# A change to a kernel

A Trainium2 kernel in raw Bass. Each change is traced through the code before it is run; then its result is given, and at the end why.

## The inputs

From the reference program:

~~~python
D_MODEL = 1024
BATCH = 1
SEQ = 256
DEPTH = 2
CHUNK = 64
N_A_LAYERS = DEPTH // 2
N_B_LAYERS = DEPTH - N_A_LAYERS
EPS = 1e-6
MA_HEADS = 8
MA_QK = 64
MA_V = D_MODEL // MA_HEADS
MA_CONV = 4
MA_QK_COLS = 2 * MA_HEADS * MA_QK
MA_PROJ = MA_QK_COLS + 2 * D_MODEL + 2 * MA_HEADS
SB_HEADS = 16
SB_DIM = D_MODEL // SB_HEADS
SB_BLOCK = 128
PEER_HEADS = 8
PEER_NKEYS = 128
PEER_EXPERTS = PEER_NKEYS * PEER_NKEYS
PEER_QDIM = 256
PEER_TOPK = 16
PEER_BLOCK = 128
N_EVEN = (DEPTH + 1) // 2
N_ODD = DEPTH // 2
DIFF_HEADS = 4
DIFF_QK_DIM = 64
DIFF_V_DIM = 2 * DIFF_QK_DIM
ATTN_Q_BLOCK = 128
MOBA_HEADS = 4
MOBA_HEAD_DIM = 128
MOBA_BLOCK = 256
MOBA_TOPK = 3
MOBA_Q_CHUNK = 64
DIFF_QK_W = DIFF_HEADS * 2 * DIFF_QK_DIM
DIFF_V_W = DIFF_HEADS * DIFF_V_DIM
MOBA_W = MOBA_HEADS * MOBA_HEAD_DIM
HY_IN_W = 2 * DIFF_QK_W + DIFF_V_W + 3 * MOBA_W
HY_MIX_W = DIFF_V_W + MOBA_W
GLA_HEADS = 4
GLA_K_W = D_MODEL // 2
GLA_V_W = D_MODEL
GLA_DK = GLA_K_W // GLA_HEADS
LN_EPS = 1e-5
def setup_inputs(seed=0):
    out = dict(first_inputs(seed))
    for name, value in second_inputs(seed + 1).items():
        if name != "x":
            out[name + "_2"] = value
    return out
def setup_inputs(seed=0):
    import zlib
    import numpy as np
    out = dict(_drawn_inputs(seed))
    spreads = {}
    factors = {'ada_b': 3.009,
     'norm_mix_g': 5.918,
     'norm_ffn_g': 4.028,
     'ma_hnorm_g': 7.322,
     'kv_ada_b': 8.0,
     'kv_norm_g': 7.892,
     'k_norm_g': 8.0,
     'sb_q_norm_g': 8.0,
     'diff_lambda_2': 2.998,
     'diff_subln_2': 30.19,
     'gla_b_gate_2': 8.0,
     'gla_norm_2': 26.594}
    for name, (base, spread) in spreads.items():
        noise = np.random.default_rng([zlib.crc32(name.encode()), seed]).standard_normal(out[name].shape)
        drawn = base * np.exp(spread * noise) if base else spread * noise
        out[name] = jnp.asarray(drawn.astype(out[name].dtype))
    for name, factor in factors.items():
        out[name] = (out[name] * factor).astype(out[name].dtype)
    return out
~~~

## The kernel

This version passes the check below. Parts that the changes do not touch are left out, as marked.

~~~python
import math
import numpy as np
import concourse.bass as bass
from concourse import mybir
from concourse.alu_op_type import AluOpType as ALU
from contextlib import ExitStack
D = 1024
T = 256
TB = T // 128
RING = 4
SPLITS = 3
EPS = 1e-6
# ... lines 13 to 22 left out
FIRST = {}
POS, ADA_POS, KINDS, BOUNDS = [], [], [], []
for _name, _pattern, _n in SEGMENTS:
    FIRST[_name] = len(POS)
# ... lines 27 to 30 left out
ADA_ROWS = len(ADA_POS) // 8
SPLIT_TURNS = (0, 1, 2, 4, 5, 6, 7, 8)
NORMS = {"mix0": (0, 0, 1), "ffn0": (1, 3, 4), "kv": (2, 8, 9), "mix1": (3, 6, 7), "ffn1": (4, 11, 12)}
LN_TURNS = {6: 0, 7: 1, 8: 2}
# ... lines 35 to 49 left out
def build(nc, io, out):
# ... lines 51 to 57 left out
    with ctx:
        def sem(name):
            return ctx.enter_context(nc.semaphore(name))
        def sbuf(name, shape, dtype=fp32):
            return ctx.enter_context(nc.sbuf_tensor(name, shape, dtype))
        ring = sbuf("weight_ring", [128, RING, D])
        x = sbuf("x", [128, TB, D])
        ident = sbuf("ident", [128, 128])
        iota = sbuf("iota", [128, 128])
        stat = sbuf("stat", [128, 256])
        wsplit = sbuf("weight_split", [128, SPLITS, 2, D], fp32r)
        hTsplit = sbuf("hT_split", [128, 2, 8, T], fp32r)
        hidden = sbuf("hidden_split", [128, 3, 2, T], fp32r)
        mods = sbuf("mods", [128, ADA_ROWS, 8])
# ... lines 72 to 79 stand in the diff
        tok = arena[:, 3 * D:5 * D].rearrange("p (a n) -> p a n", a=TB)
        COMMON = 5 * D
        normed_low = arena[:, 0:2 * D].rearrange("p (c t) -> p c t", t=T)
        normed_tok = arena[:, 3 * D:5 * D].rearrange("p (c t) -> p c t", t=T)
        HIGH, REST = 0, 1
# ... lines 85 to 107 left out
        after_dve = Chain(dve, "dve_step_done")
# ... lines 109 to 114 left out
        mods_in = sem("mods_in")
# ... lines 116 to 134 left out
        turned = sem("turned")
        turned_out = sem("turned_out")
        high_ready = sem("weight_high_ready")
        split_ready = sem("weight_split_ready")
        x_split_ready = sem("hT_split_ready")
# ... lines 140 to 146 left out
        def passes(out_, stationary, moving, start, stop):
            order = ((HIGH, HIGH), (HIGH, REST), (REST, HIGH))
            for n, (s_part, m_part) in enumerate(order):
                mm = pe.matmul(out_, stationary(s_part), moving(m_part), start=start and n == 0, stop=stop and n == 2,
                               skip_group_check=True)
            return mm
        def refilled(eng, n):
            pos = POS[n - 1] + RING
            eng.wait_ge(tile_full[slot(pos)], full(pos))
        def high(n, i=0, step=1):
            d = stride(POS, n, step, 2) if not isinstance(i, int) else 0
            act.wait_ge(tile_full[slot(POS[n])], i * (16 * d // RING) + full(POS[n]))
            if n >= SPLITS:
                act.wait_ge(tiles_used, i * step + (n - SPLITS + 1))
            act.activation(wsplit[:, n % SPLITS, HIGH, :], ring[:, slot(POS[n]), :], ACT.Copy).then_inc(high_ready, 1)
# ... lines 162 to 164 left out
        def rest(eng, n, i=0, step=1):
            eng.wait_ge(high_ready, i * step + (n + 1))
            w = wsplit[:, n % SPLITS]
            eng.tensor_tensor(w[:, REST, :], ring[:, slot(POS[n]), :], w[:, HIGH, :].bitcast(fp32), ALU.subtract).then_inc(split_ready, 1)
        def rests_pool(n0, count):
            if n0:
                pool.wait_ge(split_ready, n0)
                refilled(pool, n0)
# ... lines 173 to 180 stand in the diff
                    pe.wait_ge(split_ready, n0 + c + 1)
                w = wsplit[:, (n0 + c) % SPLITS]
                for b in range(TB) if tb is None else (tb,):
                    for half in range(2):
                        mm = passes(ps[:, bank + 2 * b + half, :], lambda part: rows_of(part, c)[:, b * 128:(b + 1) * 128],
                                    lambda part: w[:, part, half * 512:(half + 1) * 512], c == 0, c == 7)
# ... lines 187 to 202 left out
        def lin_cols(n, dst, i=0, step=1, turn=None, split=None):
            pe.wait_ge(split_ready, i * step + (n + 1))
# ... lines 205 to 211 left out
        def gate_w(part):
            return hidden[:, 0, part, 0:128].rearrange("p (c g) -> p c g", c=8)
        def gate_w_act(src):
            act.activation(gate_w(HIGH), src, ACT.Copy).then_inc(gate_w_high, 1)
        def gate_w_dve(n, src):
            dve.wait_ge(gate_w_high, n + 1)
            dve.tensor_tensor(gate_w(REST), src, gate_w(HIGH).bitcast(fp32), ALU.subtract).then_inc(gate_w_ready, 1)
# ... lines 219 to 226 stand in the diff
        def turn_pe(n, src):
            for g in range(4):
                tb, cg = divmod(g, 2)
                if cg == 0 and n in X_TURNS:
                    pe.wait_ge(x_ready if tb else x_half, X_TURNS[n])
                elif cg == 0:
                    pe.wait_ge(src_ready, src_count(n) + tb + 1)
                if g == 0 and n >= 1:
# ... lines 235 to 254 stand in the diff
            for g in range(4):
                tb, cg = divmod(g, 2)
                if cg == 0:
                    hold_pe(between if tb else ahead, bank if tb else ahead_bank)
                if cg == 0 and n in X_TURNS:
                    pe.wait_ge(x_ready if tb else x_half, X_TURNS[n])
                elif cg == 0 and n != 3:
                    pe.wait_ge(src_ready, src_count(n) + tb + 1)
                if g == 0 and n >= 1:
                    pe.wait_ge(turned_out, 4 * n)
                for q in range(4):
                    c = 4 * cg + q
# ... lines 267 to 297 stand in the diff
        var = stat[:, 2:4]
        std = stat[:, 4:6]
        rstd = stat[:, 6:8]
        def sqrt_table_act():
            act.activation(stat[:, 8:9], ident[:, 0:1], ACT.Sqrt)
        def rms_act(k, n0=None):
# ... lines 304 to 307 left out
            def root(tb):
                act.wait_ge(rms_var, 2 * k + tb + 1)
                act.activation(std[:, tb:tb + 1], var[:, tb:tb + 1], ACT.Sqrt).then_inc(rms_std, 1)
# ... lines 311 to 330 left out
        def rows_done(k, tb, done_tiles):
            if tb:
                dve.wait_ge(tiles_used, done_tiles)
# ... lines 334 to 340 left out
        def residual_dve(k, gate_k, gate, done_tiles, n0, rms=None, bank=0):
# ... lines 342 to 347 left out
            rows_done(k, 1, done_tiles)
            after_dve(gated_dve(1, gate, bank))
            if rms is not None:
                rms_var_dve(rms, 0)
            add_dve(1)
            if rms is not None:
# ... lines 354 to 368 stand in the diff
            rows_done(4 + k, tb, done_tiles)
            y = ps[:, bank + 2 * tb:bank + 2 * tb + 2, :].rearrange("p a b -> p (a b)")
# ... lines 371 to 377 left out
            after_dve(dve.reciprocal(rstd[:, tb:tb + 1], std[:, tb:tb + 1]))
        def ln_unit_dve(k, tb):
# ... lines 380 to 393 stand in the diff
            dve.wait_ge(rows_in, 16 * 2 * (k + 1))
# ... lines 395 to 424 left out
        def mod_sum_pe(row, acc, bank, i=0):
# ... lines 426 to 431 left out
        def mod_out_dve(row, bank, i=0):
# ... lines 433 to 435 left out
        def scale_dve(norm):
            k, _, scale = NORMS[norm]
# ... lines 438 to 440 left out
        def gate_spread_pe(k, bank):
            row = GATE_ROW[k]
            pe.wait_ge(mod_ready, row + 1)
            for c in range(8):
                mm = pe.matmul(ps[:, bank + c // 4, (c % 4) * 128:(c % 4 + 1) * 128], mods[:, row, c:c + 1].broadcast_to([128, 128]), ident[:],
                               start=True, stop=True)
            mm.then_inc(gate_spread, 1)
        def gate_act(k, bank, dst):
            act.wait_ge(gate_spread, k + 1)
            act.activation(dst, ps[:, bank:bank + 2, :].rearrange("p a b -> p (a b)"), ACT.Copy).then_inc(gate_ready, 1)
# ... lines 451 to 453 left out
        def dense_pe(n0, n, jbefore, turn_n):
# ... lines 455 to 476 left out
            def turn(i, first):
# ... lines 478 to 516 left out
        def dense_dve(n0, n, jbefore, pbefore, factor):
# ... lines 518 to 532 left out
            def step(j, p1, p2, i, wait, ps_=None):
# ... lines 534 to 554 left out
        ml_wg, ml_bif, ml_conv_w = ml(8, 16), ml(2, parts=8), ml(8, 4)
# ... lines 556 to 558 left out
        ml_i, ml_f, ml_lnf, ml_F, ml_u, ml_M, ml_sum, ml_nm = (ml(T, parts=8) for _ in range(8))
# ... lines 560 to 569 left out
        ml_par, ml_gates, ml_fabs, ml_exp, ml_ln, ml_M_r, ml_msum, ml_nm_ready, ml_M_out, ml_M_in = (sem("mlstm_" + s) for s in (
# ... lines 571 to 578 left out
        ML_T = FIRST["mlstm"]
        ML_O = FIRST["mlstm_out"]
        QK_BANK = (4, 5, 0, 1, 2, 3, 4, 5)
        def mlstm_pool():
# ... lines 583 to 585 left out
            for dst, src in ((ml_wg, io["ml_wg"]), (ml_bif, io["ml_bif"]), (ml_conv_w, io["ml_conv_w"]), (ml_mask, io["ml_mask"]),
                             (ml_sel, io["ml_sel"]), (ml_pick, io["ml_pick"]), (ml_hnorm, io["ml_hnorm"])):
                pool.dma_start(dst, src).then_inc(ml_par, 16)
            rests_pool(ML_T, 3)
            pool.wait_ge(ml_M_r, 1)
            pool.dma_start(ml_rows.rearrange("(h t) -> h t", t=T), ml_M).then_inc(ml_M_out, 16)
            for n in range(ML_T + 3, ML_T + 5):
# ... lines 593 to 614 stand in the diff
            pe.wait_ge(ml_conv, 6)
            def scores(h):
# ... lines 617 to 688 left out
        def mlstm_act():
# ... lines 690 to 703 left out
            def silu(c):
# ... lines 705 to 708 left out
                else:
                    act.wait_ge(ml_ones_set, 1)
                    for odd in range(2):
                        p = slice(64 * odd, 64 * odd + 64)
                        step = act.activation(ml_keys[p, 2 * (c - 4) + odd, :], y[p], ACT.Silu)
# ... lines 714 to 726 left out
            def decay(h):
# ... lines 728 to 730 left out
                for at, src, lo, tb in ((0, ml_arg, 0, 0), (128, ml_Mb, 128, 0), (T, ml_arg, 128, 1)):
                    step = act.activation(ml_e[:, h % 2, at:at + 128], src[:, h, lo:lo + 128], ACT.Exp, scale=-1.0, bias=ml_cols[:, tb, h:h + 1])
# ... lines 733 to 750 left out
            for h in range(8):
# ... lines 752 to 757 left out
                act.activation(ml_th[:, h % 2], ps[:, 6 + h % 2, 0:T], ACT.Tanh, scale=0.5).then_inc(ml_th_r, 1)
# ... lines 759 to 773 left out
        def mlstm_dve():
# ... lines 775 to 783 left out
            dve.wait_ge(mods_in, 16 * 3)
# ... lines 785 to 787 left out
            norm_turn_dve(0, normed_low)
            dve.wait_ge(ml_par, 16 * 7)
# ... lines 790 to 797 stand in the diff
            after_dve(dve.scalar_tensor_tensor(out=ml_f, in0=ml_f, scalar=0.0, in1=ml_lnf, op0=ALU.min, op1=ALU.subtract))
            after_dve(dve.tensor_tensor_scan(ml_F, ml_one, ml_f, 0.0, ALU.mult, ALU.add))
            after_dve(dve.tensor_tensor(ml_u, ml_i, ml_F, ALU.subtract))
# ... lines 801 to 803 left out
            for c in range(8):
                dve.wait_ge(ml_tap, c + 1)
                y, raw = ml_y[:, c % 2, :], ps[:, QK_BANK[c], 0:T]
                for tap in range(1, 4):
                    last = dve.scalar_tensor_tensor(out=y[:, tap:T], in0=raw[:, 0:T - tap], scalar=ml_conv_w[:, c, 3 - tap:4 - tap],
                                                    in1=y[:, tap:T], op0=ALU.mult, op1=ALU.add)
# ... lines 810 to 819 stand in the diff
                dve.wait_ge(ml_sc, h + 1)
                dve.wait_ge(ml_e_r, h + 1)
# ... lines 822 to 850 left out
            def out_rest(h):
                dve.wait_ge(ml_xh, h + 1)
                dve.tensor_tensor(mlstm_out(REST, h), ml_x[:, h % 2], mlstm_out(HIGH, h).bitcast(fp32), ALU.subtract).then_inc(ml_out, 1)
            def two_out(h):
                out(h)
                out(h + 1)
# ... lines 857 to 862 stand in the diff
            weigh(0)
            rest(dve, ML_T + 16)
            for a in (24, 25):
                ada_dve(a, ml_acc[:, 1])
            rest(dve, ML_T + 17)
# ... lines 868 to 915 left out
        STEP, ACT_J = 4, 2
# ... lines 917 to 1113 left out
        def peer_dve(l, turn):
# ... lines 1115 to 1187 left out
            def places_i(q):
                if q >= 2:
                    dve.wait_ge(pr_built, STEPS * l + q - 1)
                for a in range(STEP):
                    t = STEP * q + a
                    step = dve.tensor_scalar(pr_ohi[:, q % 2, a, :], iota[:], pr_cols[:, 0, t:t + 1], pr_cols[:, 2, t:t + 1], ALU.is_equal, ALU.mult)
# ... lines 1194 to 1255 left out
        sb_gate = sb(D)
# ... lines 1257 to 1262 left out
        def sb_params_pool():
            pool.wait_ge(x_ready, 2)
            for dst, src in ((sb_pairs, io["sb_pairs"]), (sb_mask, io["sb_mask"]), (sb_g, io["sb_gains"])):
                pool.dma_start(dst, src).then_inc(sb_par, 16)
            pool.memset(sb_f, 1.0).then_inc(sb_ones, 1)
        def sb_pe():
# ... lines 1269 to 1274 left out
            def q_sums(c):
# ... lines 1276 to 1278 left out
                for tb in range(TB):
                    at = 16 * tb + 2 * c
                    mm = pe.matmul(ps[:, 2, at:at + 2], sb_sq[:, c % 2, tb * 128:(tb + 1) * 128], sb_head, start=True, stop=True)
                mm.then_inc(sb_sums, 1)
            for c in range(8):
                if c >= 2:
                    pe.wait_ge(sb_raw, c - 1)
                lin_cols(SB_T + c, ps[:, c % 2, 0:T], turn=None if c else 2)
# ... lines 1287 to 1298 stand in the diff
            for c in range(8):
                if c >= 2:
                    pe.wait_ge(sb_q_r, c - 1)
                lin_cols(FIRST["sb_q"] + c, ps[:, c % 2, 0:T], split=None if c else sb_hq)
# ... lines 1303 to 1345 left out
        def sb_act():
# ... lines 1347 to 1355 left out
            def k_std(c):
# ... lines 1357 to 1359 left out
                act.activation(sb_std[:, c % 2], ps[:, 2 + c % 2, 0:T], ACT.Sqrt, bias=sb_gg[:, 1:2]).then_inc(sb_std_r, 1)
            sqrt_table_act()
            act.wait_ge(sb_gg_r, 1)
            for c in range(8):
                act.wait_ge(tiles_used, SB_T + c + 1)
                square(c, c % 2)
                act.activation(sb_kT[:, c, :], ps[:, c % 2, 0:T], ACT.Copy).then_inc(sb_raw, 1)
# ... lines 1367 to 1376 stand in the diff
            for c in range(6):
                more_high()
            act.wait_ge(tiles_used, FIRST["sb_v"] + 8)
            for tb in range(TB):
                rows_ = ps[:, 4 + 2 * tb:6 + 2 * tb, :].rearrange("p a (c h d) -> p (a c) h d", h=2, d=64)
                for odd in range(2):
                    step = act.activation(sb_v[:, tb, :, odd, 64 * odd:64 * odd + 64], rows_[:, :, odd, :], ACT.Copy)
                step.then_inc(sb_v_r, 1)
            for c in range(8):
                act.wait_ge(tiles_used, FIRST["sb_q"] + c + 1)
                square(8 + c, c % 2)
                act.activation(sb_qT[:, c, :], ps[:, c % 2, 0:T], ACT.Copy).then_inc(sb_q_r, 1)
# ... lines 1389 to 1394 left out
            def rests(h):
# ... lines 1396 to 1398 left out
                for tb in range(TB):
                    lo, hi = (0, 128) if tb == 0 else (128, 384)
                    step = act.activation(sb_f[:, h % 2, lo + tb:hi + tb], ps[:, 3 - h % 2, lo:hi], ACT.Sigmoid, scale=sb_rq[:, 1, 16 * tb + h:16 * tb + h + 1])
                step.then_inc(sb_f_r, 1)
            def turned_out_(h):
# ... lines 1404 to 1406 left out
                act.activation(sb_aT[:, h % 2], ps[:, 6 + h % 2, 0:384], ACT.Copy).then_inc(sb_t_r, 1)
# ... lines 1408 to 1420 left out
        def sb_dve():
# ... lines 1422 to 1426 left out
            for c in range(8):
# ... lines 1428 to 1431 left out
                for odd in range(2):
                    p = slice(64 * odd, 64 * odd + 64)
                    step = dve.scalar_tensor_tensor(out=sb_keys[p, 2 * c + odd, :], in0=sb_kT[p, c, :], scalar=sb_gg[p, 0:1], in1=r[p], op0=ALU.mult, op1=ALU.mult)
# ... lines 1435 to 1443 left out
            for odd in range(2):
                step = dve.memset(sb_v[:, :, :, odd, 64 - 64 * odd:128 - 64 * odd].rearrange("p a c d -> p (a c) d"), 0.0)
# ... lines 1446 to 1485 left out
        HY_T = FIRST["hy"]
# ... lines 1487 to 1617 left out
        SPREAD_AT = ((2, 0), (2, T), (3, 0), (2, 0))
        def hy_act():
# ... lines 1620 to 1629 left out
            def soft(u):
                kind, h, n = UNITS[u]
                scale = 64 ** -0.5 if kind == "d" else 128 ** -0.5
# ... lines 1633 to 1662 left out
            def root(j, n):
                act.wait_ge(ml_var_r, 2 + j + n)
                act.activation(hy_stat[:, 1, 2 * j:2 * j + 2 * n], hy_stat[:, 0, 2 * j:2 * j + 2 * n], ACT.Sqrt).then_inc(ml_std_r, 1)
# ... lines 1666 to 1670 left out
            for tb in range(TB):
                act.activation(hy_v[:, tb], ps[:, 2 * tb:2 * tb + 2, :].rearrange("p a b -> p (a b)"), ACT.Copy).then_inc(hy_vr, 1)
# ... lines 1673 to 1693 left out
            high(HY_O + 5)
            root(3, 1)
            scaled_high(2)
            outs(7)
# ... lines 1698 to 1704 stand in the diff
            after_dve(dve.memset(hy_dk, 0.0))
            dve.wait_ge(hy_par, 16 * 5)
# ... lines 1707 to 1713 left out
            def rotated(u):
# ... lines 1715 to 1717 left out
                first = dve.tensor_tensor(hy_t[:, 0], hy_x[:, u % 2], cos, ALU.mult)
# ... lines 1719 to 1732 left out
            def maxima(u):
                kind, h, n = UNITS[u]
                scale = 64 ** -0.5 if kind == "d" else 128 ** -0.5
# ... lines 1736 to 1768 left out
            def variance(j):
                bank, at = ((7, 0), (7, 0), (3, 384), (1, 0))[j]
# ... lines 1771 to 1775 left out
            def scaled(j):
                bank, at = SPREAD_AT[j]
# ... lines 1778 to 1819 left out
            unscaled_rest(7)
# ... lines 1821 to 1827 stand in the diff
            else:
                pool.wait_ge(x_ready, 4)
            for r, name in enumerate(("ln_mix_g", "ln_mix_b") if k % 2 == 0 else ("ln_ffn_g", "ln_ffn_b")):
                pool.dma_start(dst[:, r, :], io[name][k // 2, :].partition_broadcast(128)).then_inc(rows_in, 16)
        def mlp_pe(n, turn):
# ... lines 1833 to 1850 stand in the diff
        gl_low = gl(T, parts=16)
# ... lines 1852 to 1857 stand in the diff
        gl_p = gl(2, 4, 128)
        gl_sq = gl(4, 2 * T)
        gl_stat = gl(3, 8)
        (gl_par, gl_one_set, gl_low_d, gl_low_r, gl_gd, gl_abs, gl_ln, gl_cols, gl_vr, gl_dec, gl_zeroed, gl_e, gl_qk_r, gl_att, gl_masked, gl_off, gl_p_r,
# ... lines 1862 to 1865 left out
        GL_T = FIRST["gla"]
# ... lines 1867 to 1873 left out
        def gla_zero_pool():
            for lvl in range(GLA_LEVELS):
                for n, dst in enumerate((gl_qd, gl_kd)[:2 if lvl < GLA_LEVELS - 1 else 1]):
                    pool.wait_ge(tiles_used, FIRST["mlp0"] + 6 + 6 * lvl + 3 * n)
                    pool.memset(dst[:, lvl], 0.0).then_inc(gl_zeroed, 1)
        def gla_pool():
            pool.memset(gl_one, 1.0).then_inc(gl_one_set, 1)
            for dst, src in ((gl_wl, io["gla_low"]), (gl_wu, io["gla_up"]), (gl_bg, io["gla_bg"]), (gl_mask, io["gla_mask"]),
                             (gl_norm, io["gla_norm"])):
                pool.dma_start(dst, src).then_inc(gl_par, 16)
        def gla_pe():
            norm_turn_pe(7, x)
            pe.wait_ge(gl_par, 16 * 5)
# ... lines 1887 to 1893 stand in the diff
                    pe.wait_ge(gl_low_r, 1)
                    for h in range(4):
                        mm = pe.matmul(ps[:, 6 + h // 2, T * (h % 2):T * (h % 2) + T], gl_wu[:, h * 128:(h + 1) * 128], gl_low, start=True, stop=True)
                        if h % 2:
                            mm.then_inc(gl_gd, 1)
            lin_rows(GL_T, 0, between=gates)
# ... lines 1900 to 1909 left out
            def scores(h):
# ... lines 1911 to 1919 left out
                for n in range(GLA_LEVELS):
# ... lines 1921 to 1923 left out
                    for b in range(2):
                        at = 256 * (n % 2) + 128 * b
# ... lines 1926 to 1938 left out
            def sums(h):
# ... lines 1940 to 1944 left out
                for tb in range(TB):
                    for a in range(2):
                        at = T * a + 128 * tb
                        mm = pe.matmul(ps[:, 4, T + 2 * h + tb:T + 2 * h + tb + 1], gl_sq[:, h, at:at + 128], ones_col, start=a == 0, stop=a == 1)
                mm.then_inc(ml_ss, 1)
            def spread(h):
                pe.wait_ge(gl_rs_r, max(h, 1))
                bank, at = (7, T * h) if h < 2 else (5 + h % 2, 0)
# ... lines 1953 to 1975 left out
            def beside_out(c):
# ... lines 1977 to 1982 left out
                    sums(3)
# ... lines 1984 to 1995 stand in the diff
            after_act(act.activation(gl_l, gl_l, ACT.Exp, scale=-1.0))
            act.activation(gl_l, gl_l, ACT.Ln, bias=1.0).then_inc(gl_ln, 1)
            highs_act(GL_T + 4, 4)
            def decay(lvl):
# ... lines 2000 to 2004 left out
                act.activation(second, second, ACT.Exp, scale=1.0 / 16).then_inc(gl_e, 1)
            def col_out(c):
                act.wait_ge(tiles_used, GL_C + c + 1)
                if c < 4:
                    dst, scale = gl_r[:, c], 1.0
                elif c % 2 == 0:
                    dst, scale = gl_q[:, (c - 4) // 2], 128 ** -0.5
                else:
                    dst, scale = gl_k[:, (c - 4) // 2], 1.0
                act.activation(dst, ps[:, 4 + c % 2, 0:T], ACT.Copy, scale=scale).then_inc(gl_cols, 1)
# ... lines 2015 to 2019 left out
            act.wait_ge(tiles_used, GL_T + 8)
            for tb in range(TB):
                act.activation(gl_v[:, tb], ps[:, 2 * tb:2 * tb + 2, :].rearrange("p a b -> p (a b)"), ACT.Copy).then_inc(gl_vr, 1)
# ... lines 2023 to 2040 left out
            def root(h, n):
                act.wait_ge(ml_var_r, 6 + max(h, 1))
                act.activation(gl_stat[:, 1, 2 * h:2 * h + 2 * n], gl_stat[:, 0, 2 * h:2 * h + 2 * n], ACT.Sqrt).then_inc(ml_std_r, 1)
            def out_high(h):
                act.wait_ge(ml_x_r, 12 + h + 1)
                for c in (2 * h, 2 * h + 1):
                    if c == 3:
                        act.wait_ge(tiles_used, GL_O)
                    act.activation(mlstm_out(HIGH, c), gl_r[:, c], ACT.Copy).then_inc(ml_xh, 1)
# ... lines 2050 to 2066 left out
            high(GL_O + 4)
            root(2, 1)
            out_high(2)
            high(GL_O + 5)
            root(3, 1)
# ... lines 2072 to 2082 stand in the diff
            g, l = gla_flat(gl_g), gla_flat(gl_l)
            for h in range(4):
# ... lines 2085 to 2095 left out
            def differences(lvl):
# ... lines 2097 to 2103 left out
                dve.tensor_tensor(gla_halves(lvl, gl_qd[:, lvl])[1], b2, edge, ALU.subtract).then_inc(gl_dec, 1)
            def decayed(pair, lvl):
                at = slice(2 * T * pair, 2 * T * pair + 2 * T)
# ... lines 2107 to 2166 left out
            def out(h):
                bank, at = (7, T * h) if h < 2 else (5 + h % 2, 0)
# ... lines 2169 to 2174 left out
            def out_rest(h):
                for c in (2 * h, 2 * h + 1):
                    dve.wait_ge(ml_xh, 16 + c + 1)
                    dve.tensor_tensor(mlstm_out(REST, c), gl_r[:, c], mlstm_out(HIGH, c).bitcast(fp32), ALU.subtract).then_inc(ml_out, 1)
# ... lines 2179 to 2205 left out
            variance(3, 1)
            rstd(3, 1)
# ... lines 2208 to 2214 stand in the diff
            eng.dma_start(x[:], io["x"]).then_inc(x_in, 16)
            eng.dma_start(c_col, io["c"]).then_inc(c_in, 16)
            for s in range(RING):
                eng.dma_start(ring[:, s, :], io["stream"][s]).then_inc(tile_full[s], 16)
            def refill(pos, i, s_step, a_step, step):
                if KINDS[pos] == "s":
                    eng.wait_ge(split_ready, i * s_step + (POS.index(pos) + 1))
                else:
                    eng.wait_ge(ada_used, i * a_step + (ADA_POS.index(pos) + 1))
                src = io["stream"][pos + RING] if isinstance(i, int) else \
                    io["stream"][bass.ds(i * step + (pos + RING), 1), :, :].rearrange("a p n -> p (a n)")
                eng.dma_start(ring[:, slot(pos), :], src).then_inc(tile_full[slot(pos)], 16)
# ... lines 2227 to 2241 left out
        def _(eng):
            eng.memset(ones_col, 1.0).then_inc(ones_set, 1)
            eng.dma_start(ident[:], io["ident"]).then_inc(consts_in, 16)
            eng.dma_start(iota[:], io["iota"]).then_inc(consts_in, 16)
            eng.dma_start(mods[:], io["mods"]).then_inc(mods_in, 16)
# ... lines 2247 to 2393 left out
def kernel(**inputs):
# ... lines 2395 to 2398 left out
    io = {k: nc.dram_tensor("in_" + k, v.shape, mybir.dt.float32, kind="ExternalInput").ap() for k, v in arrays.items()}
# ... lines 2400 to 2403 left out
~~~

## The check

Each version is built for the chip and then run in the instruction-level simulator with its race detector on. The run must end, and the outputs must be finite and agree with the reference within bounds. A version can fail by a data race, a semaphore race, a deadlock, NaN or inf, wrong values, a read of memory that it has not written, or a refusal by the build. The simulator fills memory that was never written with NaN and refuses most reads of bytes that still belong to an earlier tile.

## Change 1, to the kernel above

~~~diff
--- before.py
+++ after.py
@@ -72,8 +72,7 @@
         gains = sbuf("gains", [128, len(NORMS), 8])
         ln_cols = sbuf("ln_columns", [128, 2 * len(LN_TURNS), 8])
         ROUTE, EDGE = T * 128, T * 128 + 768 + D
-        arena_r = sbuf("arena", [128, EDGE], fp32r)
-        arena = arena_r[:].bitcast(fp32)
+        arena = sbuf("arena", [128, EDGE])
         ps = ctx.enter_context(nc.psum_tensor("ps", [128, 8, 512], fp32))
         edge_a, edge_b = arena[:, ROUTE:ROUTE + 768], arena[:, ROUTE + 768:EDGE]
         rows = arena[:, 0:3 * D].rearrange("p (r n) -> p r n", r=3)
@@ -173,8 +172,8 @@
             for n in range(n0, n0 + count):
                 rest(pool, n)
         def chunk_split(turn, c):
-            if turn is not None and c % 4 == 0:
-                pe.wait_ge(x_split_ready, 4 * SPLIT_TURNS.index(turn) + 3 + c // 4)
+            if turn is not None and c in (0, 4, 6):
+                pe.wait_ge(x_split_ready, 4 * SPLIT_TURNS.index(turn) + {0: 2, 4: 3, 6: 4}[c])
         def lin_rows(n0, bank, turn=None, tail=False, split=None, split0=0, between=None, rows_of=lambda part, c: hTsplit[:, part, c, :]):
             def tile(c, tb):
                 if tb in (None, 0):
@@ -219,8 +218,8 @@
         X_TURNS = {5: 4, 6: 5, 7: 6, 8: 7}
         def src_count(n):
             return 2 * (n - sum(m < n for m in (3, *X_TURNS)))
-        HOLDS = {0: (0, 2, 0, 30, 2), 1: (28, 2, 0, 28, 2), 2: (28, 5, 0, 28, 0), 4: (28, 5, 0, 28, 0), 6: (28, 1, 10, 28, 1),
-                 7: (28, 7, 10, 28, 0), 8: (28, 6, 10, 28, 0)}
+        HOLDS = {1: (28, 2, 4, 14, 2), 2: (28, 5, 4, 14, 0), 4: (28, 5, 4, 14, 0), 6: (0, 1, 26, 14, 1),
+                 7: (0, 7, 26, 14, 0), 8: (0, 6, 26, 14, 0)}
         def hold_pe(times, bank):
             for _ in range(times):
                 pe.transpose(ps[:, bank, 0:128], ident[:], ident[:])
@@ -235,20 +234,31 @@
                     pe.wait_ge(turned_out, 4 * n)
                 for q in range(4):
                     c = 4 * cg + q
-                    mm = pe.transpose(ps[:, 4 + g, q * 128:(q + 1) * 128], src[:, tb, c * 128:(c + 1) * 128], ident[:])
+                    bank, at = (6 + q // 2, T * (q % 2) + 128 * tb) if cg else (4 + tb, 128 * q)
+                    mm = pe.transpose(ps[:, bank, at:at + 128], src[:, tb, c * 128:(c + 1) * 128], ident[:])
                 mm.then_inc(turned, 1)
-        def turn_act(n, dst=hTsplit[:, HIGH]):
-            for g in range(4):
-                tb, cg = divmod(g, 2)
-                act.wait_ge(turned, 4 * n + g + 1)
-                act.activation(dst[:, 4 * cg:4 * cg + 4, tb * 128:(tb + 1) * 128],
-                               ps[:, 4 + g, :].rearrange("p (q t) -> p q t", q=4), ACT.Copy).then_inc(turned_out, 1)
+        def turned_half(tb):
+            return ps[:, 4 + 2 * tb, :].rearrange("p (q t) -> p q t", q=4)
+        def half_of(v, tb):
+            return v[:, 0:4, tb * 128:(tb + 1) * 128]
+        def pair_of(v, m):
+            return v[:, 4 + 2 * m:6 + 2 * m, :]
+        def turn_act(n):
+            high = hTsplit[:, HIGH]
+            for tb in range(TB):
+                act.wait_ge(turned, 4 * n + 2 * tb + 1)
+                act.activation(half_of(high, tb), ps[:, 4 + tb, :].rearrange("p (q t) -> p q t", q=4), ACT.Copy).then_inc(turned_out, 1)
+            act.wait_ge(turned, 4 * n + 4)
+            for m in range(2):
+                act.activation(pair_of(high, m), ps[:, 6 + m, :].rearrange("p (c t) -> p c t", c=2), ACT.Copy).then_inc(turned_out, 1)
         def turn_rest_dve(n):
-            for g in range(4):
-                tb, cg = divmod(g, 2)
-                part = lambda k: hTsplit[:, k, 4 * cg:4 * cg + 4, tb * 128:(tb + 1) * 128]
-                dve.wait_ge(turned_out, 4 * n + g + 1)
-                dve.tensor_tensor(part(REST), ps[:, 4 + g, :].rearrange("p (q t) -> p q t", q=4), part(HIGH).bitcast(fp32),
+            high, low = (hTsplit[:, k] for k in (HIGH, REST))
+            for tb in range(TB):
+                dve.wait_ge(turned_out, 4 * n + tb + 1)
+                dve.tensor_tensor(half_of(low, tb), ps[:, 4 + tb, :].rearrange("p (q t) -> p q t", q=4), half_of(high, tb).bitcast(fp32), ALU.subtract).then_inc(x_split_ready, 1)
+            for m in range(2):
+                dve.wait_ge(turned_out, 4 * n + 3 + m)
+                dve.tensor_tensor(pair_of(low, m), ps[:, 6 + m, :].rearrange("p (c t) -> p c t", c=2), pair_of(high, m).bitcast(fp32),
                                   ALU.subtract).then_inc(x_split_ready, 1)
         def norm_turn_pe(n, src=tok):
             ahead, ahead_bank, between, behind, bank = HOLDS.get(n, (0,) * 5)
@@ -267,31 +277,48 @@
                     mm = pe.transpose(ps[:, 4 + g, q * 128:(q + 1) * 128], src[:, tb, c * 128:(c + 1) * 128], ident[:])
                 mm.then_inc(turned, 1)
             hold_pe(behind, bank)
-        def norm_turn_act(n, scale, bias, normed):
-            for g in range(4):
-                tb, cg = divmod(g, 2)
-                act.wait_ge(turned, 4 * n + g + 1)
-                for q in range(4):
-                    c = 4 * cg + q
-                    step = act.activation(normed[:, c, tb * 128:(tb + 1) * 128], ps[:, 4 + g, q * 128:(q + 1) * 128], ACT.Identity,
-                                          scale=scale[:, c:c + 1], bias=bias[:, c:c + 1])
-                step.then_inc(turned_out, 1)
+        def half_out_act(n, tb, scale, bias, normed):
+            act.wait_ge(turned, 4 * n + 2 * tb + 1)
+            for c in range(4):
+                step = act.activation(normed[:, c, tb * 128:(tb + 1) * 128], turned_half(tb)[:, c], ACT.Identity, scale=scale[:, c:c + 1], bias=bias[:, c:c + 1])
+            step.then_inc(turned_out, 1)
+        def pairs_out_act(n, scale, bias, normed):
+            act.wait_ge(turned, 4 * n + 4)
+            for c in range(4, 8):
+                step = act.activation(normed[:, c].rearrange("p (b t) -> p b t", b=2), ps[:, 5:8:2, 128 * (c - 4):128 * (c - 4) + 128], ACT.Identity,
+                                      scale=scale[:, c:c + 1], bias=bias[:, c:c + 1])
+                if c % 2:
+                    step.then_inc(turned_out, 1)
         def modulated_turn_act(n, norm, scaled, normed=normed_low):
             k, shift, _ = NORMS[norm]
             act.wait_ge(scale_ready, scaled)
-            norm_turn_act(n, gains[:, k], mods[:, shift], normed)
-        def ln_turn_act(n, normed):
-            k = LN_TURNS[n]
-            act.wait_ge(mods_in, 16 * 3)
-            norm_turn_act(n, ln_cols[:, 2 * k], ln_cols[:, 2 * k + 1], normed)
+            for tb in range(TB):
+                half_out_act(n, tb, gains[:, k], mods[:, shift], normed)
+            pairs_out_act(n, gains[:, k], mods[:, shift], normed)
+        def half_high_dve(n, tb, normed):
+            dve.wait_ge(turned_out, 4 * n + tb + 1)
+            after_dve(dve.tensor_copy(half_of(hTsplit[:, HIGH], tb), half_of(normed, tb)))
+        def half_rest_dve(n, tb, normed):
+            high, low = (half_of(hTsplit[:, k], tb) for k in (HIGH, REST))
+            dve.tensor_tensor(low, half_of(normed, tb), high.bitcast(fp32), ALU.subtract).then_inc(x_split_ready, 1)
+        def pairs_split_dve(n, normed):
+            for m in range(2):
+                high, low = (pair_of(hTsplit[:, k], m) for k in (HIGH, REST))
+                dve.wait_ge(turned_out, 4 * n + 3 + m)
+                after_dve(dve.tensor_copy(high, pair_of(normed, m)))
+                dve.tensor_tensor(low, pair_of(normed, m), high.bitcast(fp32), ALU.subtract).then_inc(x_split_ready, 1)
         def norm_turn_dve(n, normed):
-            for g in range(4):
-                tb, cg = divmod(g, 2)
-                part = lambda k: hTsplit[:, k, 4 * cg:4 * cg + 4, tb * 128:(tb + 1) * 128]
-                src = normed[:, 4 * cg:4 * cg + 4, tb * 128:(tb + 1) * 128]
-                dve.wait_ge(turned_out, 4 * n + g + 1)
-                after_dve(dve.tensor_copy(part(HIGH), src))
-                dve.tensor_tensor(part(REST), src, part(HIGH).bitcast(fp32), ALU.subtract).then_inc(x_split_ready, 1)
+            for tb in range(TB):
+                half_high_dve(n, tb, normed)
+                half_rest_dve(n, tb, normed)
+            pairs_split_dve(n, normed)
+        def ln_turn_dve(n, normed, n0):
+            half_rest_dve(n, 0, normed)
+            refilled(dve, n0)
+            rest(dve, n0)
+            half_high_dve(n, 1, normed)
+            half_rest_dve(n, 1, normed)
+            pairs_split_dve(n, normed)
         def turned_all(n):
             pe.wait_ge(turned_out, 4 * n + 4)
         ss = stat[:, 0:2]
@@ -354,15 +381,28 @@
                 rms_tok_dve(rms, 0)
                 rms_var_dve(rms, 1)
                 rms_tok_dve(rms, 1)
-        def ln_act(k, n0=None):
-            sqrt_table_act()
-            for tb in range(TB):
-                if n0 is not None:
-                    high(n0 + tb)
+        def ln_act(k, n0=None, turn=None, normed=None, beside=None):
+            def root(tb):
                 act.wait_ge(ln_var, 2 * k + tb + 1)
                 act.activation(std[:, tb:tb + 1], var[:, tb:tb + 1], ACT.Sqrt).then_inc(ln_std, 1)
-            if n0 is not None:
-                high(n0 + 2)
+            sqrt_table_act()
+            if turn is None:
+                for tb in range(TB):
+                    root(tb)
+                return
+            r = LN_TURNS[turn]
+            columns = ln_cols[:, 2 * r], ln_cols[:, 2 * r + 1]
+            high(n0)
+            root(0)
+            high(n0 + 1)
+            act.wait_ge(mods_in, 16 * 3)
+            half_out_act(turn, 0, *columns, normed)
+            high(n0 + 2)
+            root(1)
+            if beside is not None:
+                beside()
+            half_out_act(turn, 1, *columns, normed)
+            pairs_out_act(turn, *columns, normed)
         bn = stat[:, 16:40].rearrange("p (a b c) -> p a b c", a=2, b=2)
         agg = stat[:, 40:44].rearrange("p (a b) -> p a b", a=2)
         def ln_sum_dve(k, tb, done_tiles, bank=0):
@@ -380,14 +420,13 @@
             ln_rstd_dve(k, tb)
             dve.tensor_scalar(x[:, tb], x[:, tb], agg[:, tb, 0:1], rstd[:, tb:tb + 1], ALU.subtract,
                               ALU.mult).then_inc(x_ready if tb else x_half, 1)
-        def layer_norm_dve(k, done_tiles, n0, bank=0):
+        def layer_norm_dve(k, done_tiles, turn, normed, bank=0):
             ln_sum_dve(k, 0, done_tiles, bank)
             ln_var_dve(k, 0)
-            refilled(dve, n0)
-            rest(dve, n0)
+            ln_unit_dve(k, 0)
             ln_sum_dve(k, 1, done_tiles, bank)
-            ln_unit_dve(k, 0)
             ln_var_dve(k, 1)
+            half_high_dve(turn, 0, normed)
             ln_unit_dve(k, 1)
         def affine_dve(k, turn):
             dve.wait_ge(turned, 4 * turn + 4)
@@ -593,22 +632,25 @@
                 rest(pool, n)
             pool.wait_ge(ml_M_out, 16)
             pool.dma_start(ml_Mb.rearrange("p h t -> p (h t)"), ml_rows.partition_broadcast(128)).then_inc(ml_M_in, 16)
-            for n in range(ML_T + 5, ML_T + 8):
+            for n in range(ML_T + 5, ML_T + 10):
                 rest(pool, n)
         def mlstm_pe():
             pe.wait_ge(ones_set, 1)
             mod_sum_pe(0, ml_acc[:, 0], 0)
+            norm_turn_pe(0)
             mod_sum_pe(1, ml_acc[:, 1], 1)
-            norm_turn_pe(0)
+            hold_pe(24, 2)
             pe.wait_ge(ml_par, 16 * 7)
             pe.wait_ge(gate_w_ready, 1)
             for g in range(2):
                 for c in range(8):
                     chunk_split(0, c)
-                    mm = passes(ps[0:8, 6 + g, 0:T], lambda part: gate_w(part)[:, c, 8 * g:8 * g + 8], lambda part: hTsplit[:, part, c, :],
+                    mm = passes(ps[0:8, 2 + g, 0:T], lambda part: gate_w(part)[:, c, 8 * g:8 * g + 8], lambda part: hTsplit[:, part, c, :],
                                 c == 0, c == 7)
             mm.then_inc(ml_gates, 1)
             for c in range(8):
+                if c == 4:
+                    pe.wait_ge(ml_fabs, 1)
                 if c >= 6:
                     pe.wait_ge(ml_conv, c - 5)
                 lin_cols(ML_T + c, ps[:, QK_BANK[c], 0:T])
@@ -790,8 +832,8 @@
             gate_w_dve(0, ml_wg)
             dve.wait_ge(ml_gates, 1)
             dve.wait_ge(ml_ones_set, 3)
-            after_dve(dve.tensor_scalar(ml_i, ps[0:8, 6, 0:T], ml_bif[:, 0:1], None, ALU.add))
-            after_dve(dve.tensor_scalar(ml_f, ps[0:8, 7, 0:T], ml_bif[:, 1:2], None, ALU.add))
+            after_dve(dve.tensor_scalar(ml_i, ps[0:8, 2, 0:T], ml_bif[:, 0:1], None, ALU.add))
+            after_dve(dve.tensor_scalar(ml_f, ps[0:8, 3, 0:T], ml_bif[:, 1:2], None, ALU.add))
             dve.scalar_tensor_tensor(out=ml_lnf, in0=ml_f, scalar=-1.0, in1=ml_f, op0=ALU.mult, op1=ALU.max).then_inc(ml_fabs, 1)
             after_dve(dve.tensor_scalar(ml_hnorm, ml_hnorm, 0.5, None, ALU.mult))
             dve.wait_ge(ml_ln, 1)
@@ -810,10 +852,7 @@
                     if tap < 3:
                         after_dve(last)
                 last.then_inc(ml_conv, 1)
-            refilled(dve, ML_T + 8)
-            rest(dve, ML_T + 8)
             ada_dve(16, ml_acc[:, 0])
-            rest(dve, ML_T + 9)
             dve.wait_ge(ml_M_in, 16)
             dve.tensor_tensor(ml_arg, ml_Mb, ml_mask.unsqueeze(1).broadcast_to([128, 8, T]), ALU.add).then_inc(ml_arg_r, 1)
             def weigh(h):
@@ -857,6 +896,7 @@
                 out_rest(h)
                 out_rest(h + 1)
             ada_dve(17, ml_acc[:, 0])
+            refilled(dve, ML_T + 10)
             for c in range(2, 8):
                 rest(dve, ML_T + 8 + c)
                 ada_dve(16 + c, ml_acc[:, 0])
@@ -1287,12 +1327,13 @@
                 if c == 0:
                     norm_turn_pe(3)
                 elif c == 1:
-                    turned_all(3)
-                    gate_spread_pe(2, 4)
                     pe.wait_ge(sb_par, 16 * 3)
                     k_sums(0)
                 else:
                     k_sums(c - 1)
+                if c == 4:
+                    turned_all(3)
+                    gate_spread_pe(2, 4)
             pe.wait_ge(gate_ready, 3)
             lin_rows(FIRST["sb_v"], 4, between=lambda c: k_sums(7) if c == 0 else None)
             pe.wait_ge(sb_raw, 8)
@@ -1367,10 +1408,10 @@
                 more_high()
                 if c == 0:
                     modulated_turn_act(3, "mix1", 4, sb_normed)
-                if c == 1:
-                    gate_act(2, 4, sb_gate)
                 if c:
                     k_std(c - 1)
+                if c == 5:
+                    gate_act(2, 4, sb_gate)
             more_high()
             more_high()
             k_std(7)
@@ -1698,7 +1739,7 @@
             high(HY_O + 6)
             scaled_high(3)
             high(HY_O + 7)
-            ln_act(0, FIRST["mlp0"])
+            ln_act(0, FIRST["mlp0"], 6, normed_tok)
         def hy_dve():
             turn_rest_dve(5)
             rests_dve(HY_T)
@@ -1821,7 +1862,7 @@
             rstd(3, 1)
             scaled(3)
             out_rest(6, hy_o[:, 3])
-            layer_norm_dve(0, HY_T + 32, FIRST["mlp0"], bank=4)
+            layer_norm_dve(0, HY_T + 32, 6, normed_tok, bank=4)
         def ln_pool(k, dst):
             if k:
                 pool.wait_ge(x_affine, k)
@@ -1833,18 +1874,20 @@
             norm_turn_pe(turn, x)
             dense_pe(FIRST[f"mlp{n}"], 32, 256 + 32 * n, turn)
         def mlp_act(n, turn):
-            ln_turn_act(turn, normed_tok)
             dense_act(FIRST[f"mlp{n}"], 32, 256 + 32 * n, ACT.Relu)
-            ln_act(2 * n + 1, None if n else GL_T)
+            if n:
+                ln_act(3)
+            else:
+                ln_act(1, GL_T, 7, gl_normed, gla_gate_act)
         def mlp_dve(n, turn):
-            norm_turn_dve(turn, normed_tok)
+            ln_turn_dve(turn, normed_tok, FIRST[f"mlp{n}"])
             rests_dve(FIRST[f"mlp{n}"])
             affine_dve(2 * n, turn)
             dense_dve(FIRST[f"mlp{n}"], 32, 256 + 32 * n, 32 * n, lambda j, i: activated[:, j % 3, :])
             if n:
                 last_norm_dve(3, FIRST["mlp1"] + 64)
             else:
-                layer_norm_dve(1, FIRST["mlp0"] + 64, GL_T)
+                layer_norm_dve(1, FIRST["mlp0"] + 64, 7, gl_normed)
         gl = Place(2 * D, EDGE)
         gl_wl, gl_wu, gl_bg = gl(8, 16), gl(512, parts=16), gl(4)
         gl_mask, gl_norm = gl(GLA_LEVELS, 128), gl(2)
@@ -1852,6 +1895,7 @@
         gl_q, gl_k, gl_b, gl_one = gl(4, T), gl(4, T), gl(4, T), gl(T)
         gl_qd, gl_kd = gl(GLA_LEVELS, 4 * T), gl(GLA_LEVELS - 1, 4 * T)
         gl_v = gl(TB, D)
+        gl_normed = gl_v.rearrange("p a n -> p (a n)").rearrange("p (c t) -> p c t", t=T)
         gl_r = gl(8, T)
         gl_g, gl_l = gl(4, T), gl(4, T)
         gl_m = gl(GLA_LEVELS * T)
@@ -1887,7 +1931,7 @@
             pe.wait_ge(gate_w_ready, 2)
             for c in range(8):
                 chunk_split(7, c)
-                mm = passes(ps[0:16, 6, 0:T], lambda part: gate_w(part)[:, c, :], lambda part: hTsplit[:, part, c, :], c == 0, c == 7)
+                mm = passes(ps[0:16, 4, 0:T], lambda part: gate_w(part)[:, c, :], lambda part: hTsplit[:, part, c, :], c == 0, c == 7)
             mm.then_inc(gl_low_d, 1)
             def gates(c):
                 if c == 0:
@@ -1984,12 +2028,12 @@
                 elif c == 3:
                     spread(3)
             lin_rows(GL_O, 0, None, True, split=ml_out, split0=16, between=beside_out, rows_of=mlstm_out)
-        def gla_act():
+        def gla_gate_act():
             act.wait_ge(gl_par, 16 * 5)
             gate_w_act(gl_wl)
-            ln_turn_act(7, gl_v.rearrange("p a n -> p (a n)").rearrange("p (c t) -> p c t", t=T))
+        def gla_act():
             act.wait_ge(gl_low_d, 1)
-            act.activation(gl_low, ps[0:16, 6, 0:T], ACT.Copy).then_inc(gl_low_r, 1)
+            act.activation(gl_low, ps[0:16, 4, 0:T], ACT.Copy).then_inc(gl_low_r, 1)
             act.activation(stat[:, 9:10], ident[:, 0:1], ACT.Exp)
             highs_act(GL_T + 3, 1)
             act.wait_ge(gl_abs, 1)
@@ -2072,11 +2116,11 @@
             high(GL_O + 6)
             out_high(3)
             high(GL_O + 7)
-            ln_act(2, FIRST["mlp1"])
+            ln_act(2, FIRST["mlp1"], 8, normed_tok)
         def gla_dve():
             dve.wait_ge(gl_par, 16 * 5)
             gate_w_dve(1, gl_wl)
-            norm_turn_dve(7, gl_v.rearrange("p a n -> p (a n)").rearrange("p (c t) -> p c t", t=T))
+            ln_turn_dve(7, gl_normed, GL_T)
             rests_dve(GL_T)
             rest(dve, GL_T + 3)
             dve.wait_ge(gl_one_set, 1)
@@ -2208,7 +2252,7 @@
             out(3)
             out_rest(3)
             affine_dve(1, 7)
-            layer_norm_dve(2, GL_T + 32, FIRST["mlp1"])
+            layer_norm_dve(2, GL_T + 32, 8, normed_tok)
         block = ctx.enter_context(nc.Block())
         @block.sync
         def _(eng):
~~~

### Trace

1. The hunks in order.
- The arena is declared fp32; `arena_r` goes.
- `chunk_split` waits at c 0, 4, 6 for +2, +3, +4.
- `HOLDS`: new counts, no entry 0.
- `turn_pe`: c 4..7 go to banks 6, 7, the tb1 half to bank 5. `turn_act` and `turn_rest_dve` follow.
- Norm turns are drained as two halves, then two chunk pairs.
- `ln_act`, `layer_norm_dve`: the first half of the turn moves inside the norm.
- Pool takes rests ML_T+8 and +9.
- mLSTM: second modulation sum after the turn, gate banks 6, 7 to 2, 3, a `ml_fabs` wait.
- DVE loses two rests and gains `refilled(dve, ML_T + 10)`.
- sb: gate spread moves to c 4, its copy to c 5.
- hy, mlp, gla calls follow; `gl_normed` names `gl_v`; gla gate bank 6 becomes 4.

2. Is anything still named `arena_r`? No printed line uses it; lines 85 to 107 and the `Place` and `mlstm_out` definitions are left out. Printed arena uses are fp32 views. The fp32r views printed are of `wsplit`, `hTsplit` and `hidden`, whose declarations stay fp32r.

3. Does the split count match its waits? For turn 0 DVE increments after half 0 (1), half 1 (2), pair 0 (3), pair 1 (4). c 0 waits for 2, so chunks 0..3 are ready for both tb; c 4 waits for 3 (chunks 4, 5); c 6 waits for 4. For turn 4, index 3, c 0 waits for 14. Turn 8, index 7: 30, 31, 32. The four increments per turn are kept.

4. Norm turn layout. PE still writes `4 + g`: g 0 bank 4 (tb0, c 0..3), g 1 bank 5 (tb0, c 4..7), g 2 bank 6, g 3 bank 7. `turned_half(tb)` is `4 + 2 * tb`: banks 4 and 6, waits 4n+1 and 4n+3. Pair c 4 reads `ps[:, 5:8:2, 0:128]`, banks 5 and 7, into a [128, 2, 128] view of `normed[:, 4]`. c 7 reads columns 384:512. `turned_out` rises at both halves, c 5 and c 7: four. Each DVE wait names the right one.

5. The x turn. g 0: bank 4; g 1: q 0, 1 to bank 6 at columns 0 and 256, q 2, 3 to bank 7; g 2: bank 5; g 3: banks 6, 7 at 128 and 384. ACT reads bank 4 at count 4n+1, bank 5 at 4n+3, and 6, 7 only at 4n+4, so it meets no PE write. DVE reads each bank after ACT's increment for it, which keeps the two readers apart as the Trainium skill's "PSUM — Partial Sum Buffer" page demands.

6. What did g 1 touch before? Bank 5; now 6 and 7, and for turn 5 it needs of `x` only `x_half` 4. Could DVE still be reading tb1's peer result in those banks? The peer result's banks stand in left-out lines; printed `residual_dve` defaults to bank 0, which would place tb1 in 2, 3. Open, with nothing printed against it.

7. Can a consumer start in a bank still being drained, now that c 0 waits for only +2? In a norm turn banks 4 and 6 are free then, 5 and 7 not. mLSTM gates use 2, 3; gla's gate uses 4; kv's first column and the row products shown use 0 to 3. `dense_pe`'s first bank is left out: 4 or 6 would be clean. By its second column the c 6 wait has passed.

8. mLSTM banks. mod_sum 0 writes bank 0, mod_sum 1 bank 1, the holds bank 2, the gates 2 and 3. DVE reads 2 and 3 with `after_dve`, then raises `ml_fabs`. Columns c 0..3 take banks 4, 5, 0, 1; c 4 takes bank 2 after `pe.wait_ge(ml_fabs, 1)`. DVE reaches that increment from `ml_gates`, raised before the columns, so there is no cycle.

9. Does turning before mod_sum 1 deadlock? PE's turn 0 needs `src_ready` from DVE's rms rows. `mod_out_dve(1)` needs the later mod_sum; three lines follow `dve.wait_ge(mods_in, 16 * 3)`. The rms rows would have to stand before them, and their lines are left out. ACT waits for `scale_ready`, but turn 0 has no `turned_out` wait on PE, so PE proceeds to mod_sum 1 regardless.

10. Rests and `split_ready`. Pool now increments for ML_T+5 to +9 in program order. DVE resumes at +10 after `refilled(dve, ML_T + 10)`, which waits for the tile at `POS[ML_T + 9] + RING`; sync issues that load after `split_ready` reaches ML_T+10. Hence DVE's increment cannot overtake Pool's. Does that load need DVE? Of the tiles that DVE uses, at most ada tiles, and 16 and 17 are used before the wait; what else it needs of DVE, such as `ml_M_r`, comes earlier in DVE's order. `rest` waits for `high_ready`, which orders its ring and `wsplit` reads.

11. sb. `turned_all(3)` precedes the spread into banks 4, 5. Columns are in 0, 1 and k sums in 2, 3, so the delay disturbs neither. PE issues it at c 4; ACT copies at c 5; PE waits for `gate_ready` 3 before `lin_rows(..., 4)`. DVE's turn 3 split is left out; a wait for the full count 16 holds in both orders.

12. The layer norm with a turn, k 0, turn 6. DVE: sum 0, var 0, unit 0 (`x_half` 5). ACT: high n0, root 0, high n0+1, then half 0 after `turned` 25. PE transposes tb0 into 4, 5 while DVE sums tb1 from 6, 7: separate banks; g 2 into bank 6 waits for `x_ready` 5, after that sum. DVE var 1, then half_high 0 waits for `turned_out` 25. ACT's half 0 needs only high n0+1 and unit 0, both earlier. high n0+2 needs `tiles_used` n0 and a tile loaded after an old rest. Root 1 needs var 2, already given. No cycle.

13. Does half_high 0 overwrite `hTsplit` under the last products? ln_sum of tb1 contains `rows_done`, whose `if tb:` waits for all `done_tiles`, and it comes first. ACT's write of `normed_tok` follows PE's transpose, issued behind the products; the Trainium skill's TensorE page says matmuls complete in program order.

14. Holds at turns 6 to 8 now precede nothing; the `between` ones use bank 1 or 0. With y in banks 0..3 (turns 7, 8), bank 0 belongs to tb0, read before `x_half`. In `HOLDS[1]`, 2 and 4 the banks are unchanged.

15. gla. `gla_gate_act` runs after root 1, so tiles_used has reached the end of mlp0 and `hidden[:, 0]` is free. It waits for `gl_par`; `gla_pool` has no wait of its own, though its call site is unseen. DVE's unit 1 does not need the copy. `gate_w_dve` then waits for `gate_w_high` 2. Bank 4: its half was drained before +1, ACT copies it to `gl_low`, PE waits for `gl_low_r` before going on; banks 6, 7 for the up product come after the c 6 wait.

16. DVE order after the norm: half_rest 0 reads the HIGH half that `after_dve` completed, `refilled`, rest n0, half 1, pairs, then `rests_dve`. The rests keep their order, and `refilled` needs only rest n0-1.

17. Weighing. No printed line fails. The riskiest new access is PE's gate product starting at +2; `ps[0:8, 2 + g, 0:T]` and the `ml_fabs` wait close it. What stays open is unseen: dense's first bank, the peer result's banks, the place of the rms rows, turn 3's split, the call site of `gla_pool`, another use of `arena_r`. A pass is forecast; a bank conflict would be the next likeliest result.

Verdict before the run: it passes the check (chance of passing: 74 in 100).

### Result

The version passed the check. It also gave the right result on a Trainium2 chip.

## Why change 1 passed

A near version failed with a data race:

~~~text
PsumBankConflict: PSUM bank conflict (core 0): DVE READ(ps) and the earlier Activation READ(ps) both use PSUM bank 6, partitions 0-31, and nothing orders them: the earlier instruction is Activation instruction #2118 and engine DVE is only synchronized with Activation instructions through #2117.
Prior Instruction I-23140 : ACT Activation out=[dt.float32r@hT_split_set+1536:[[4096, 128], [1, 512]]] in=[dt.float32@ps_set+3328:[[4096, 128], [128, 2], [512, 2], [1, 128]], 0, 1, 0] func=ActivationFunctionType.Copy  update:S[turned_out]++1
[cut]
~~~

From that version to this one (the hunks that bear on the fault; 7 others are left out):

~~~diff
--- before.py
+++ after.py
@@ -260,5 +259,5 @@
             for m in range(2):
                 dve.wait_ge(turned_out, 4 * n + 3 + m)
-                dve.tensor_tensor(by_blocks(pair_of(low, m)), ps[:, 6:8, 256 * m:256 * m + 256].rearrange("p b (c t) -> p c b t", c=2), by_blocks(pair_of(high, m)).bitcast(fp32),
+                dve.tensor_tensor(pair_of(low, m), ps[:, 6 + m, :].rearrange("p (c t) -> p c t", c=2), pair_of(high, m).bitcast(fp32),
                                   ALU.subtract).then_inc(x_split_ready, 1)
         def norm_turn_pe(n, src=tok):
~~~

In the x turn, ACT and DVE both read the transposed values from PSUM. DVE's read of pair 0 may start once `turned_out` reaches 4n + 3, while ACT's copy of pair 1 is still running. Nothing orders those two reads, so they must use different banks.

The placement `(6 + q // 2, T * (q % 2) + 128 * tb)` puts chunks 4 and 5 wholly in bank 6 and chunks 6 and 7 wholly in bank 7. ACT and DVE both read `ps[:, 6 + m, :]` for pair m. DVE on bank 6 can therefore run beside ACT on bank 7, and DVE's read of bank 7 waits for 4n + 4. The halves are kept apart in the same way by `ps[:, 4 + tb, :]`.

The near version laid the pairs out by token block, and both engines read `ps[:, 6:8, 256 * m:256 * m + 256]`. The printed instruction I-23140 reads from offset 3328 = 6 * 512 + 256 and writes at 1536 = 6 * 256, so it is ACT's m = 1 copy. The DVE read, known to be synchronized only through #2117, is likely the m = 0 subtract.

The deciding rule is in the message and also on the Trainium skill's PSUM page: two engines may not use one bank and quadrant at once, even when both only read.

The trace in hindsight. The forecast was right, and step 5 decided it: "DVE reads each bank after ACT's increment for it" holds with the pair layout. Step 17 ranked a gate product as riskiest, whereas the near run failed in the x turn.

Step 7 is false in "the row products shown use 0 to 3": `lin_rows(FIRST["sb_v"], 4` uses banks 4 to 7. Step 12 is false in "needs only high n0+1 and unit 0": the half also waits for `mods_in` 48, which the step leaves out, and for `turned` 25, which the step itself names earlier. Step 1 is too narrow in "the first half of the turn moves inside the norm": that fits DVE's HIGH copy, but `ln_act` now holds ACT's whole drain of the turn, both halves and both pairs.

Steps 2, 6, 7, 9, 11 and 15 left points on left-out lines. The pass settles them for the simulator's checks, and the chip run gave the right result.

To carry over. When two engines drain the same PSUM tile in pieces, with the second engine one piece behind the first and nothing else ordering their reads, check that no two pieces share a bank and quadrant, because disjoint columns of one bank and quadrant still conflict even between two reads.
